# Two-layer trunk: pooling mixer, windowed sink attention, convolutional gated feed-forward, RMS norms

A Trainium2 kernel in Tile, and a series of changes to it. Each change is traced through the code, then its result is given.

The kernel keeps the residual `h` in eight feature-major tiles of 128 by 512 and runs the pooling layer, two halves of each feed-forward, the attention layer and the final norm over them. Most products are made from `F32R` high and low parts, three matmuls each in `mm3`, accumulating in one of eight PSUM banks that `bank` hands out in rings. In attention, `scores`, `transposed` and `weighted` form a software pipeline over 16 units of key head and query block, while `fill` slips query projections and output projections between them. The scalar, vector and GpSimd engines split operands and form the softmax, the scalar and vector engines evacuate PSUM, and weights stream in on the sync queue. Tiles of one tag share a fixed number of slots, and the scheduler derives semaphore waits from the reads and writes of tiles and banks.

## The reference

~~~python
import math
import jax
import jax.numpy as jnp
from jax import lax
import numpy as np
D_MODEL = 1024
BATCH = 1
SEQ = 512
DEPTH = 2
N_MIXERS = 2
N_POOL_LAYERS = (DEPTH + 1) // 2
N_ATTN_LAYERS = DEPTH // 2
POOL_WINDOWS = (2, 4, 8, 16)
N_POOL_GROUPS = len(POOL_WINDOWS)
POOL_GC = D_MODEL // N_POOL_GROUPS
HEAD_DIM = 64
N_HEADS = D_MODEL // HEAD_DIM
N_KV_HEADS = 4
N_GROUPS = N_HEADS // N_KV_HEADS
WINDOW = 128
BLOCK = 128
QKV_DIM = (N_HEADS + 2 * N_KV_HEADS) * HEAD_DIM
D_FF = 2816
CONV_W = 3
RMS_EPS = 1e-6
kernel_name = "hybrid_pool_swa_sink_alibi_convffn"
def rms_norm(x, g):
    xf = x.astype(jnp.float32)
    y = xf * lax.rsqrt(jnp.mean(xf * xf, axis=-1, keepdims=True) + RMS_EPS)
    return (y * g.astype(jnp.float32)).astype(x.dtype)
def alibi_slopes(n_heads):
    h = jnp.arange(1, n_heads + 1, dtype=jnp.float32)
    return jnp.exp2(-8.0 / n_heads * h)
def pool_mixer(h, w, b, scale):
    B, S, D = h.shape
    hf = h.astype(jnp.float32)
    csum = jnp.cumsum(hf, axis=1)
    t1 = jnp.arange(1, S + 1)
    outs = []
    for gi, win in enumerate(POOL_WINDOWS):
        sl = slice(gi * POOL_GC, (gi + 1) * POOL_GC)
        c = csum[..., sl]
        lo = jnp.pad(c, ((0, 0), (win, 0), (0, 0)))[:, :S]
        count = jnp.minimum(t1, win).astype(jnp.float32)
        mean = (c - lo) / count[None, :, None]
        outs.append(mean - hf[..., sl])
    p = jnp.stack(outs, axis=2).astype(h.dtype)
    y = jnp.einsum('bsgc,gcd->bsgd', p, w) + b
    return y.reshape(B, S, D) * scale
def swa_sink_attention(h, w_qkv, b_qkv, sinks, w_o):
    B, S, _ = h.shape
    nb = S // BLOCK
    qkv = h @ w_qkv + b_qkv
    q = qkv[..., :N_HEADS * HEAD_DIM].reshape(B, nb, BLOCK, N_KV_HEADS, N_GROUPS, HEAD_DIM)
    k = qkv[..., N_HEADS * HEAD_DIM:(N_HEADS + N_KV_HEADS) * HEAD_DIM].reshape(B, S, N_KV_HEADS, HEAD_DIM)
    v = qkv[..., (N_HEADS + N_KV_HEADS) * HEAD_DIM:].reshape(B, S, N_KV_HEADS, HEAD_DIM)
    def band(t):
        tp = jnp.pad(t, ((0, 0), (BLOCK, 0), (0, 0), (0, 0)))[:, :S]
        prev = tp.reshape(B, nb, BLOCK, N_KV_HEADS, HEAD_DIM)
        cur = t.reshape(B, nb, BLOCK, N_KV_HEADS, HEAD_DIM)
        return jnp.concatenate([prev, cur], axis=2)
    kb, vb = band(k), band(v)
    scores = jnp.einsum('bnqkgd,bnskd->bnkgqs', q, kb).astype(jnp.float32) * (HEAD_DIM ** -0.5)
    qi = jnp.arange(BLOCK)[:, None]
    kj = jnp.arange(2 * BLOCK)[None, :]
    dist = qi + BLOCK - kj
    key_pos = jnp.arange(nb)[:, None] * BLOCK - BLOCK + jnp.arange(2 * BLOCK)[None, :]
    mask = ((dist >= 0) & (dist < WINDOW))[None] & (key_pos >= 0)[:, None, :]
    slopes = alibi_slopes(N_HEADS).reshape(N_KV_HEADS, N_GROUPS)
    bias = -slopes[:, :, None, None] * dist.astype(jnp.float32)[None, None]
    scores = jnp.where(mask[None, :, None, None], scores + bias, -jnp.inf)
    sink = sinks.astype(jnp.float32).reshape(N_KV_HEADS, N_GROUPS)[None, None, :, :, None, None]
    m = jnp.maximum(jnp.max(scores, axis=-1, keepdims=True), sink)
    p = jnp.exp(scores - m)
    denom = jnp.sum(p, axis=-1, keepdims=True) + jnp.exp(sink - m)
    probs = (p / denom).astype(v.dtype)
    o = jnp.einsum('bnkgqs,bnskd->bnqkgd', probs, vb).reshape(B, S, N_HEADS * HEAD_DIM)
    return o @ w_o
def conv_glu_ffn(h, w_in, conv_w, conv_b, w_out):
    u = h @ w_in
    c = lax.conv_general_dilated(
        u, conv_w[:, None, :].astype(u.dtype), window_strides=(1,),
        padding=[(CONV_W - 1, 0)], dimension_numbers=('NWC', 'WIO', 'NWC'),
        feature_group_count=2 * D_FF) + conv_b
    a, g = c[..., :D_FF], c[..., D_FF:]
    return (a * jax.nn.silu(g)) @ w_out
def setup_inputs(seed: int = 0) -> dict:
    key = jax.random.key(seed)
    ks = jax.random.split(key, 16)
    f32 = jnp.float32
    nrm = lambda k, shape, s: jax.random.normal(k, shape, f32) * s
    return {
        "x": nrm(ks[0], (BATCH, SEQ, D_MODEL), 1.0),
        "pool_w": nrm(ks[1], (N_POOL_LAYERS, N_POOL_GROUPS, POOL_GC, POOL_GC), POOL_GC ** -0.5),
        "pool_b": nrm(ks[2], (N_POOL_LAYERS, N_POOL_GROUPS, POOL_GC), 0.02),
        "pool_scale": 1.0 + nrm(ks[3], (N_POOL_LAYERS, D_MODEL), 0.05),
        "attn_w_qkv": nrm(ks[4], (N_ATTN_LAYERS, D_MODEL, QKV_DIM), D_MODEL ** -0.5),
        "attn_b_qkv": nrm(ks[5], (N_ATTN_LAYERS, QKV_DIM), 0.02),
        "attn_sinks": nrm(ks[6], (N_ATTN_LAYERS, N_HEADS), 0.5),
        "attn_w_o": nrm(ks[7], (N_ATTN_LAYERS, N_HEADS * HEAD_DIM, D_MODEL), (N_HEADS * HEAD_DIM) ** -0.5),
        "norm_mix": 1.0 + nrm(ks[8], (DEPTH, D_MODEL), 0.05),
        "norm_ffn": 1.0 + nrm(ks[9], (DEPTH, D_MODEL), 0.05),
        "ffn_w_in": nrm(ks[10], (DEPTH, D_MODEL, 2 * D_FF), D_MODEL ** -0.5),
        "ffn_conv_w": nrm(ks[11], (DEPTH, CONV_W, 2 * D_FF), CONV_W ** -0.5),
        "ffn_conv_b": nrm(ks[12], (DEPTH, 2 * D_FF), 0.02),
        "ffn_w_out": nrm(ks[13], (DEPTH, D_FF, D_MODEL), D_FF ** -0.5),
        "norm_f": 1.0 + nrm(ks[14], (D_MODEL,), 0.05),
    }
def reference(x, pool_w, pool_b, pool_scale, attn_w_qkv, attn_b_qkv, attn_sinks, attn_w_o,
              norm_mix, norm_ffn, ffn_w_in, ffn_conv_w, ffn_conv_b, ffn_w_out, norm_f):
    h = x
    for i in range(DEPTH):
        hn = rms_norm(h, norm_mix[i])
        j = i // N_MIXERS
        if i % N_MIXERS == 0:
            mix = pool_mixer(hn, pool_w[j], pool_b[j], pool_scale[j])
        else:
            mix = swa_sink_attention(hn, attn_w_qkv[j], attn_b_qkv[j], attn_sinks[j], attn_w_o[j])
        h = h + mix
        hn = rms_norm(h, norm_ffn[i])
        h = h + conv_glu_ffn(hn, ffn_w_in[i], ffn_conv_w[i], ffn_conv_b[i], ffn_w_out[i])
    return rms_norm(h, norm_f)
_drawn_inputs = setup_inputs
def setup_inputs(seed=0):
    import zlib
    import numpy as np
    out = dict(_drawn_inputs(seed))
    spreads = {}
    factors = {'pool_b': 2.841, 'attn_b_qkv': 4.116, 'attn_sinks': 3.635, 'ffn_conv_b': 3.384}
    for name, (base, spread) in spreads.items():
        noise = np.random.default_rng([zlib.crc32(name.encode()), seed]).standard_normal(out[name].shape)
        drawn = base * np.exp(spread * noise) if base else spread * noise
        out[name] = jnp.asarray(drawn.astype(out[name].dtype))
    for name, factor in factors.items():
        out[name] = (out[name] * factor).astype(out[name].dtype)
    return out
~~~

## The kernel

This version passes the check below.

~~~python
from contextlib import ExitStack
import concourse.bass as bass
import concourse.tile as tile
from concourse import mybir
from concourse._compat import with_exitstack
from concourse.masks import make_identity
F32 = mybir.dt.float32
F32R = mybir.dt.float32r
I32 = mybir.dt.int32
AF = mybir.ActivationFunctionType
ALU = mybir.AluOpType
AX = mybir.AxisListType
P = 128
D = 1024
S = 512
NC = D // P
NT = S // P
WINDOWS = (2, 4, 8, 16)
BW = P + 16
FF = 2816
NF = FF // P
NFH = NF // 2
HD = 64
NH = 16
NKV = 4
EPS = 1e-6
MASKED = -1.0e32
V_PB = 0
V_PS = V_PB + NC
V_NM = V_PS + NC
V_NFF = V_NM + 2 * NC
V_NFIN = V_NFF + 2 * NC
V_BQKV = V_NFIN + NC
V_CW = V_BQKV + 12
V_CB = V_CW + 2 * 3 * 2 * NF
V_BV = V_CB + 2 * 2 * NF
V_SINK = V_BV + 256
NV = V_SINK + NH
@with_exitstack
def trunk(ctx: ExitStack, tc: tile.TileContext, x_tok, x_t, vecs, w_pool, w_kq, w_v, w_o, w_in, w_out, out_a, out_b):
    nc = tc.nc
    V, A, G, T = nc.vector, nc.scalar, nc.gpsimd, nc.tensor
    PSUM = bass.MemoryType.PSUM
    cst = ctx.enter_context(tc.tile_pool(name="cst", bufs=1))
    wp = ctx.enter_context(tc.tile_pool(name="wp", bufs=4))
    xp = ctx.enter_context(tc.tile_pool(name="xp", bufs=NC))
    sm = ctx.enter_context(tc.tile_pool(name="sm", bufs=2))
    def small(pool, n, words, dt=F32, **kw):
        return pool.tile([P, words], dt, **kw)[:, :n]
    pp = ctx.enter_context(tc.tile_pool(name="pp", bufs=1, space=PSUM))
    banks = [pp.tile([P, S], F32, name=f"bank{i}") for i in range(8)]
    rings = {}
    def bank(tag):
        rings[tag].append(rings[tag].pop(0))
        return banks[rings[tag][-1]]
    def mm3(ps, w, x, start, stop, **kw):
        (wh, wl), (xh, xl) = w, x
        T.matmul(ps, lhsT=wh, rhs=xh, start=start, stop=False, **kw)
        T.matmul(ps, lhsT=wh, rhs=xl, start=False, stop=False, **kw)
        T.matmul(ps, lhsT=wl, rhs=xh, start=False, stop=stop, **kw)
    def fetch(src, n, name):
        raw = wp.tile([P, 1024], F32, tag="raw", name=f"{name}_raw", bufs=3)
        nc.sync.dma_start(raw[:, :n], src)
        return raw
    def weights(src, n, name, eng=None, raw=None):
        raw = raw or fetch(src, n, name)
        h = wp.tile([P, 1024], F32R, tag="wh", name=f"{name}_h")
        l = wp.tile([P, 1024], F32R, tag="wl", name=f"{name}_l")
        A.activation(h[:, :n], raw[:, :n], AF.Copy)
        (eng or V).tensor_tensor(l[:, :n], raw[:, :n], h[:, :n].bitcast(F32), ALU.subtract)
        return h, l
    def part(w, k, m=P):
        return tuple(t[:, k * m : (k + 1) * m] for t in w)
    def in_weights(layer, j, s, eng=None, raw=None):
        return weights(w_in[layer, j, s], D, f"wi{layer}_{j}_{s}", eng, raw)
    def out_weights(layer, half, m):
        w = [
            weights(w_out[layer, half, m, :, a * P : b * P], (b - a) * P, f"wo{layer}_{half}_{m}_{a}")
            for a, b in ((0, 6), (6, NFH))
        ]
        return [part(w[k // 6], k % 6) for k in range(NFH)]
    def kept_weights(layer, half, m):
        res = []
        for a in range(0, NFH, 4):
            n = (min(a + 4, NFH) - a) * P
            raw = fetch(w_out[layer, half, m, :, a * P : a * P + n], n, f"wk{m}_{a}")
            h = xp.tile([P, S], F32R, tag="xh", name=f"wk{m}_{a}_h")
            l = xp.tile([P, S], F32R, tag="xl", name=f"wk{m}_{a}_l")
            A.activation(h[:, :n], raw[:, :n], AF.Copy)
            V.tensor_tensor(l[:, :n], raw[:, :n], h[:, :n].bitcast(F32), ALU.subtract)
            res += [part((h, l), k) for k in range(n // P)]
        return res
    eps = small(cst, 1, 32, name="eps")
    V.memset(eps, EPS)
    def load_root(x, name):
        A.activation(small(sm, 1, 32, tag="root", name=name), x, AF.Sqrt)
    load_root(eps, "root0")
    first = tc.tile_pool(name="first", bufs=1)
    fst = first.__enter__()
    xt = fst.tile([P, NT, D], F32, name="xt")
    for i in range(NT):
        nc.sync.dma_start(xt[:, i, :], x_tok[i * P : (i + 1) * P, :])
    vec = small(cst, NV, -(-NV // 64) * 64, name="vec")
    wpool_raw = [fst.tile([P, 1024], F32, name=f"wpool{g}_raw") for g in range(2)]
    for g in range(2):
        nc.sync.dma_start(wpool_raw[g], w_pool[:, g * 1024 : (g + 1) * 1024])
    nc.sync.dma_start(vec, vecs)
    h = [xp.tile([P, S], F32, tag="h", name=f"h{c}") for c in range(NC)]
    def col(i):
        return vec[:, i : i + 1]
    ident = cst.tile([P, P], F32, name="ident")
    make_identity(nc, ident)
    rc = small(fst, 16, 64, name="rc")
    for t in range(15):
        G.memset(rc[:, t : t + 1], 1.0 / (t + 1))
    band = fst.tile([P, 8, BW], F32, name="band")
    for edge in (True, False):
        for g, w in enumerate(WINDOWS):
            b = band[:, 4 * edge + g, :]
            G.memset(b, 1.0 / w)
            G.affine_select(b, b, [[1, BW]], ALU.is_ge, 0.0, base=0, channel_multiplier=-1)
            G.affine_select(b, b, [[-1, BW]], ALU.is_ge, 0.0, base=w - 1, channel_multiplier=1)
            G.affine_select(b, b, [[1, BW]], ALU.not_equal, 1.0 / w - 1.0, base=0, channel_multiplier=-1)
            if edge:
                f = b[:, : w - 1]
                G.affine_select(f, rc[:, : w - 1], [[1, w - 1]], ALU.is_ge, 0.0, base=0, channel_multiplier=-1)
                G.tensor_tensor(f, f, ident[:, : w - 1], ALU.subtract)
    ones = cst.tile([P, P], F32, name="ones")
    G.memset(ones, 1.0)
    def rsqrt_mean(dst, ssq, n, root=False):
        def tmp(k, dt=F32):
            return small(sm, n, 16, dt, tag=f"rs_{k}", name=f"rs_{k}", bufs=4)
        v = tmp("v")
        y = tmp("y")
        if root:
            A.activation(y, ssq, AF.Sqrt, bias=eps, scale=1.0 / D)
            V.tensor_scalar(v, ssq, -0.5 / D, -0.5 * EPS, ALU.mult, ALU.add)
            V.reciprocal(y, y)
        else:
            V.tensor_scalar(v, ssq, 1.0 / D, EPS, ALU.mult, ALU.add)
            sh = tmp("i", I32)
            V.tensor_scalar(sh, v.bitcast(I32), 1, None, ALU.logical_shift_right)
            V.tensor_scalar(y.bitcast(I32), sh, -1.0, float(0x5F3759DF), ALU.mult, ALU.add)
            V.tensor_scalar(v, v, -0.5, None, ALU.mult)
        t = tmp("t")
        steps = 1 if root else 3
        for it in range(steps):
            z = dst if it == steps - 1 else y
            if n == 1:
                V.scalar_tensor_tensor(t, y, y, v, ALU.mult, ALU.mult)
            else:
                V.tensor_tensor(t, y, y, ALU.mult)
                V.tensor_tensor(t, t, v, ALU.mult)
            V.scalar_tensor_tensor(z, t, 1.5, y, ALU.add, ALU.mult)
    class Norm:
        def __init__(self, name):
            self.name = name
            self.acc = None
        def square(self, c, lo, hi):
            sq = sm.tile([P, S], F32, tag="sq", name=f"{self.name}_sq{c}_{lo}")
            A.activation(sq[:, lo:hi], h[c][:, lo:hi], AF.Square)
            return sq
        def add(self, c, lo=0, hi=S, eng=G):
            if self.acc is None:
                self.acc = sm.tile([P, S], F32, tag="sqa", name=f"{self.name}_acc", bufs=1)
                A.activation(self.acc[:, lo:hi], h[c][:, lo:hi], AF.Square)
                return
            sq = self.square(c, lo, hi)
            eng.tensor_tensor(self.acc[:, lo:hi], self.acc[:, lo:hi], sq[:, lo:hi], ALU.add)
        def stats(self, ps, tiles=range(NT)):
            n = len(tiles)
            for i, j in enumerate(tiles):
                T.matmul(ps[:, 2 * i : 2 * i + 2], lhsT=self.acc[:, j * P : (j + 1) * P], rhs=ones[:, :2], start=True, stop=True)
            r = small(sm, NT, 32, tag="r", name=f"{self.name}_r")
            rsqrt_mean(r[:, :n], ps[:, : 2 * n].rearrange("p (a b) -> p a b", b=2)[:, :, 0], n)
            return r
        def spread(self, ps, r, tiles=range(NT)):
            dg = sm.tile([P, S], F32, tag="sq", name=f"{self.name}_d")
            for i, j in enumerate(tiles):
                sl = slice(j * P, (j + 1) * P)
                V.tensor_scalar(dg[:, sl], ident, r[:, i : i + 1], None, ALU.mult)
                T.matmul(ps[:, sl], lhsT=ones, rhs=dg[:, sl], start=True, stop=True)
            rb = sm.tile([P, S], F32, tag="rb", name=f"{self.name}_rb", bufs=1)
            lo, hi = tiles[0] * P, (tiles[-1] + 1) * P
            A.activation(rb[:, lo:hi], ps[:, lo:hi], AF.Copy)
            return rb
    def split_scaled(src, g, name):
        xh = xp.tile([P, S], F32R, tag="xh", name=f"{name}_h")
        xl = xp.tile([P, S], F32R, tag="xl", name=f"{name}_l")
        A.activation(xh, src, AF.Copy, scale=g)
        V.scalar_tensor_tensor(xl, src, g, xh.bitcast(F32), ALU.mult, ALU.subtract)
        return xh, xl
    def pool_mixer(norm, xs, ws):
        r0 = small(fst, NT, 32, name="r0")
        ss0 = small(fst, NT, 32, name="ss0")
        warm = small(fst, BW, 192, name="warm")
        V.memset(warm, 0.0)
        for i in range(12):
            T.matmul(banks[-1][:, :BW], lhsT=warm[:, :P], rhs=warm, start=True, stop=True)
        for i in range(NT):
            junk = fst.tile([P, D], F32, tag="junk", name=f"junk{i}")
            A.activation(junk, xt[:, i, :], AF.Square, accum_out=ss0[:, i : i + 1])
            rsqrt_mean(r0[:, i : i + 1], ss0[:, i : i + 1], 1, root=True)
            V.tensor_scalar(xt[:, i, :], xt[:, i, :], r0[:, i : i + 1], None, ALU.mult)
            n = min(BW, S - i * P)
            for c in range(NC):
                T.matmul(
                    banks[c][:, i * P : i * P + n],
                    lhsT=xt[:, i, c * P : (c + 1) * P],
                    rhs=band[:, (0 if i else 4) + c // 2, :n],
                    start=(i == 0),
                    stop=(i == NT - 1),
                    skip_group_check=True,
                )
        wpool = []
        for g in range(4):
            raw = wpool_raw[g // 2][:, (g % 2) * 512 : (g % 2 + 1) * 512]
            hh = fst.tile([P, 512], F32R, name=f"wpool{g}_h")
            ll = fst.tile([P, 512], F32R, name=f"wpool{g}_l")
            A.activation(hh, raw, AF.Copy)
            G.tensor_tensor(ll, raw, hh.bitcast(F32), ALU.subtract)
            wpool.append((hh, ll))
        pre = [(0, 1), (0, 0), (1, 1), (1, 0)]
        raws = [fetch(w_in[0, j, t], D, f"wi0_{j}_{t}") for j, t in pre[:3]] + [None]
        for c in range(NC):
            nc.sync.dma_start(h[c], x_t[:, c, :])
        pool_x = []
        for c in range(NC):
            pool_x.append(split_scaled(banks[c], col(V_NM + c), f"px{c}"))
            if c % 2:
                ws.append(in_weights(0, *pre[c // 2], G, raws[c // 2]))
        bs = small(cst, NC, 64, name="bs")
        V.tensor_tensor(bs, vec[:, V_PB : V_PB + NC], vec[:, V_PS : V_PS + NC], ALU.mult)
        for c in range(NC):
            A.activation(h[c], h[c], AF.Identity, bias=bs[:, c : c + 1])
            g = c // 2
            ps = bank("ps")
            for k in range(2):
                w = tuple(t[:, k * 256 + (c % 2) * P :][:, :P] for t in wpool[g])
                mm3(ps, w, pool_x[2 * g + k], k == 0, k == 1)
            V.scalar_tensor_tensor(h[c], ps, col(V_PS + c), h[c], ALU.mult, ALU.add)
            xs.append(split_scaled(h[c], col(V_NFF + c), f"f0x{c}"))
            norm.add(c)
    def conv_chunk(fp, layer, ps, rb, m, name):
        u = fp.tile([P, S], F32, tag="u", name=f"{name}_u", bufs=3)
        V.tensor_tensor(u, ps, rb, ALU.mult)
        cw = [col(V_CW + (layer * 3 + t) * 2 * NF + m) for t in range(3)]
        t = fp.tile([P, S], F32, tag="t", name=f"{name}_t", bufs=4)
        A.activation(t, u, AF.Identity, bias=col(V_CB + layer * 2 * NF + m), scale=cw[2])
        V.scalar_tensor_tensor(t[:, 1:], u[:, : S - 1], cw[1], t[:, 1:], ALU.mult, ALU.add)
        V.scalar_tensor_tensor(t[:, 2:], u[:, : S - 2], cw[0], t[:, 2:], ALU.mult, ALU.add)
        return t
    def mlp_in(fp, layer, half, xs, norm, rb, ws0=None):
        todo = [(j, s) for j in range(half * NFH, (half + 1) * NFH) for s in (1, 0)]
        groups = [[t] for t in todo] if rb is not None else [todo[:4]] + [[t] for t in todo[4:]]
        z, conv, pend, r = [], {}, [], None
        for group in groups:
            ws = ws0 or [in_weights(layer, j, s) for j, s in group]
            ws0 = None
            pss = [bank("ps") for j, s in group]
            for k in range(NC):
                for w, ps in zip(ws, pss):
                    mm3(ps, part(w, k), xs[k], k == 0, k == NC - 1)
            pend += zip(group, pss)
            if rb is None:
                if r is None:
                    r = norm.stats(bank("aux"))
                    continue
                rb = norm.spread(bank("aux"), r)
            for (j, s), ps in pend:
                conv[s] = conv_chunk(fp, layer, ps, rb, s * NF + j, f"c{layer}_{j}_{s}")
                if s == 1:
                    A.activation(conv[1], conv[1], AF.Silu)
                    continue
                zz = fp.tile([P, S], F32, tag="zz", name=f"zz{layer}_{j}")
                V.tensor_tensor(zz, conv[0], conv[1], ALU.mult)
                zh = fp.tile([P, S], F32R, tag="zh", name=f"zh{layer}_{j}", bufs=NFH + 2)
                zl = fp.tile([P, S], F32R, tag="zl", name=f"zl{layer}_{j}", bufs=NFH + 2)
                A.activation(zh, zz, AF.Copy)
                V.tensor_tensor(zl, zz, zh.bitcast(F32), ALU.subtract)
                z.append((zh, zl))
            pend = []
        return z, rb
    def mlp_out(layer, half, z, after):
        for m in range(NC):
            w = out_weights(layer, half, m)
            ps = bank("ps")
            for k in range(NFH):
                mm3(ps, w[k], z[k], k == 0, k == NFH - 1)
            V.tensor_tensor(h[m], ps, h[m], ALU.add)
            if after is not None:
                after(m)
    norm0, norm1, norm2, norm3 = (Norm(f"n{i}") for i in range(4))
    xs0, xs1, xs2 = [], [], []
    def after0(m):
        xs1.append(split_scaled(h[m], col(V_NM + NC + m), f"ax{m}"))
        norm1.add(m)
    rings.update(ps=[0, 1, 2, 3, 4, 5], aux=[6, 7])
    ws0 = []
    pool_mixer(norm0, xs0, ws0)
    first.__exit__(None, None, None)
    with tc.tile_pool(name="fp0", bufs=2) as fp:
        z, rb = mlp_in(fp, 0, 0, xs0, norm0, None, ws0)
        mlp_out(0, 0, z, None)
        z, rb = mlp_in(fp, 0, 1, xs0, None, rb)
        mlp_out(0, 1, z, after0)
    rings.update(t=[6, 7], s=[2, 3, 4], pj=[5, 0], av=[1])
    with tc.tile_pool(name="ap", bufs=2) as ap:
        dist = ap.tile([P, 2 * P], F32, name="dist", bufs=1)
        G.iota(dist, [[1, 2 * P]], base=-P, channel_multiplier=-1, allow_small_or_imprecise_dtypes=True)
        G.affine_select(dist, dist, [[-1, 2 * P]], ALU.is_ge, MASKED, base=P, channel_multiplier=1)
        G.affine_select(dist, dist, [[1, 2 * P]], ALU.is_gt, MASKED, base=0, channel_multiplier=-1)
        slopes = [2.0 ** (-8.0 / NH * (i + 1)) for i in range(NH)]
        qs = small(ap, NC, 32, name="qs", bufs=1)
        for i in range(NH):
            G.memset(qs[(i % 2) * HD : (i % 2 + 1) * HD, i // 2 : i // 2 + 1], HD**-0.5 / slopes[i])
        bqs = small(ap, NC, 32, name="bqs", bufs=1)
        V.tensor_tensor(bqs, vec[:, V_BQKV : V_BQKV + 8], qs, ALU.mult)
        vh = ap.tile([P, NT, 9 * HD], F32R, name="vh", bufs=1)
        vl = ap.tile([P, NT, 9 * HD], F32R, name="vl", bufs=1)
        for t in (vh, vl):
            G.memset(t.bitcast(F32), 0.0)
        nsink = small(ap, NH, 64, name="nsink", bufs=1)
        V.tensor_scalar(nsink, vec[:, V_SINK : V_SINK + NH], -1.0, None, ALU.mult)
        def proj(i, ps, ks=range(NC), w=None):
            w = w or weights(w_kq[i], D, f"kq{i}", G if i > 3 else V)
            for k in ks:
                mm3(ps, part(w, k), xs1[k], k == 0, k == NC - 1)
            return w
        kps = [bank("t") for c in range(2)]
        kw = [weights(w_kq[i], D, f"kq{i}") for i in range(2)]
        w0 = weights(w_kq[2], D, "kq2")
        wv = [weights(w_v[:, :1024], 1024, "wv0")]
        for k in range(NC):
            for c in range(2):
                proj(c, kps[c], [k], kw[c])
        r = norm1.stats(bank("av"))
        qps = bank("pj")
        proj(2, qps, w=w0)
        rb = norm1.spread(bank("s"), r)
        wv.append(weights(w_v[:, 1024:], 1024, "wv1"))
        vps = [bank("s") for a in range(2)]
        for j in range(NT):
            for k in range(NC):
                xk = tuple(t[:, j * P : (j + 1) * P] for t in xs1[k])
                wk = part(wv[k // 4], k % 4, 256)
                mm3(vps[j // 2][:, (j % 2) * 256 : (j % 2 + 1) * 256], xk, wk, k == 0, k == NC - 1)
        ku = []
        for c in range(2):
            u = ap.tile([P, S], F32, name=f"ku{c}", bufs=1)
            V.tensor_tensor(u, kps[c], rb, ALU.mult)
            V.tensor_scalar(u, u, col(V_BQKV + 8 + c), None, ALU.add)
            ku.append(u)
        def keys(n):
            src = slice((n % 2) * HD, (n % 2 + 1) * HD)
            dst = slice((1 - n % 2) * HD, (2 - n % 2) * HD)
            u = ku[n // 2]
            kh = ap.tile([P, S], F32R, tag="kh", name=f"kh{n}")
            kl = ap.tile([P, S], F32R, tag="kl", name=f"kl{n}")
            A.activation(kh[src], u[src], AF.Copy)
            V.tensor_tensor(kl[src], u[src], kh[src].bitcast(F32), ALU.subtract)
            A.activation(kh[dst], u[src], AF.Copy)
            V.tensor_copy(kl[dst], kl[src].bitcast(F32))
            return kh, kl
        def queries(c, ps):
            u = sm.tile([P, S], F32, tag="sq", name=f"q{c}_u")
            V.tensor_tensor(u, ps, rb, ALU.mult)
            A.activation(u, u, AF.Identity, scale=qs[:, c : c + 1], bias=bqs[:, c : c + 1])
            res = []
            for par in range(2):
                src = slice(par * HD, (par + 1) * HD)
                dst = slice((1 - par) * HD, (2 - par) * HD)
                t = ap.tile([P, S], F32R, tag="q", name=f"q{c}_{par}", bufs=8)
                A.activation(t[src], u[src], AF.Copy)
                V.tensor_tensor(t[dst], u[src], t[src].bitcast(F32), ALU.subtract)
                res.append(t)
            return res
        key = {0: keys(0)}
        q = {0: queries(0, qps)}
        qps = bank("pj")
        proj(3, qps)
        for j in range(NT):
            ps = vps[j // 2][:, (j % 2) * 256 : (j % 2 + 1) * 256]
            vv = ap.tile([P, 256], F32, tag="vv", name=f"vv{j}", bufs=1)
            V.scalar_tensor_tensor(vv, ps, r[:, j : j + 1], vec[:, V_BV : V_BV + 256], ALU.mult, ALU.add)
            dh, dl = (t[:, j, : 8 * HD].rearrange("p (n z d) -> p n z d", n=4, z=2)[:, :, 1, :] for t in (vh, vl))
            v4 = vv.rearrange("p (n d) -> p n d", n=4)
            A.activation(dh, v4, AF.Copy)
            V.tensor_tensor(dl, v4, dh.bitcast(F32), ALU.subtract)
        q[1] = queries(1, qps)
        oh = ap.tile([P, NC, S], F32R, name="oh", bufs=1)
        ol = ap.tile([P, NC, S], F32R, name="ol", bufs=1)
        wo_w, wo_ps = {}, {}
        def fill_q(c):
            st = {}
            for k in range(NC):
                if k == 0:
                    st["ps"] = bank("pj")
                    st["w"] = None
                st["w"] = proj(2 + c, st["ps"], [k], st["w"])
                if k == NC - 1:
                    q[c] = queries(c, st["ps"])
                yield
        def wo_steps(m, ks):
            for k in ks:
                mm3(wo_ps[m], part(wo_w[m], k), (oh[:, k, :], ol[:, k, :]), k == 0, k == NC - 1)
                yield
        def fill_wo(m, tag, ks):
            if m not in wo_w:
                wo_w[m] = weights(w_o[m], D, f"wo{m}", G if m < 4 else V)
                wo_ps[m] = bank(tag)
            yield from wo_steps(m, ks)
        def work():
            for c in range(2, NC):
                for _ in fill_q(c):
                    yield 0
            for m, ks in ((0, range(4)), (1, range(4)), (0, range(4, 6)), (1, range(4, 6))):
                yield 2 * ks.stop
                for _ in fill_wo(m, "pj", ks):
                    yield 2 * ks.stop
            for m in range(2, 4):
                yield NU
                for _ in fill_wo(m, "s", range(6)):
                    yield NU
        units = [(n, b) for n in range(NKV) for b in range(NT)]
        NU = len(units)
        todo = work()
        need, done = [0], [0]
        def fill(upto, have):
            while done[0] < upto and need[0] <= have:
                need[0] = next(todo, 100)
                done[0] += 1
        def scores(n, b):
            w = P if b == 0 else 2 * P
            neg = small(ap, 4, 32, tag="neg", name=f"neg{n}{b}", bufs=3)
            den = small(ap, 4, 16, tag="den", name=f"den{n}{b}", bufs=3)
            es = small(ap, 4, 16, tag="es", name=f"es{n}{b}", bufs=3)
            sink = nsink[:, 4 * n : 4 * n + 4]
            kk = max(b - 1, 0) * P
            sc = []
            for pr in range(2):
                ps = bank("s")
                st = ap.tile([P, 2, 2 * P], F32, tag="sc", name=f"sc{n}{b}{pr}", bufs=6)
                for par in range(2):
                    o = ps[:, par * 256 : par * 256 + 256]
                    qt = q[2 * n + pr][par][:, b * P : (b + 1) * P]
                    for x, kt in enumerate(key[n]):
                        T.matmul(o, lhsT=qt, rhs=kt[:, kk : kk + 256], start=x == 0, stop=x == 1)
                for par in range(2):
                    i = 2 * pr + par
                    V.tensor_tensor_reduce(
                        out=st[:, par, :w],
                        in0=ps[:, par * 256 : par * 256 + w],
                        in1=dist[:, 2 * P - w :],
                        scale=-slopes[4 * n + i],
                        scalar=sink[:, i : i + 1],
                        op0=ALU.add,
                        op1=ALU.min,
                        accum_out=neg[:, i : i + 1],
                    )
                sc.append(st)
            G.tensor_tensor(es, neg, sink, ALU.subtract)
            heads = [sc[i // 2][:, i % 2, :w] for i in range(4)]
            for i, t in enumerate(heads):
                A.activation(t, t, AF.Exp, bias=neg[:, i : i + 1], scale=-1.0, accum_out=den[:, i : i + 1])
            A.activation(es, es, AF.Exp)
            V.tensor_tensor(den, den, es, ALU.add)
            V.reciprocal(den, den)
            for i, t in enumerate(heads):
                G.tensor_scalar(t, t, den[:, i : i + 1], 1.0, ALU.mult, ALU.mult)
            return sc
        def transposed(n, b, sc):
            pt = []
            for kb in range(1 if b == 0 else 2):
                ps = bank("t")
                for i in range(4):
                    T.transpose(ps[:, i * P : (i + 1) * P], sc[i // 2][:, i % 2, kb * P : (kb + 1) * P], ident)
                th = ap.tile([P, S], F32R, tag="th", name=f"th{n}{b}{kb}")
                tl = ap.tile([P, S], F32R, tag="tl", name=f"tl{n}{b}{kb}")
                A.activation(th, ps, AF.Copy)
                V.tensor_tensor(tl, ps, th.bitcast(F32), ALU.subtract)
                pt.append((th, tl))
            return pt
        def weighted(n, b, pt):
            ps = bank("av")[:, : 2 * P]
            steps = [(kb, par) for kb in range(len(pt)) for par in range(2)]
            for i, (kb, par) in enumerate(steps):
                j = b - len(pt) + 1 + kb
                c0 = (2 * n + 1) * HD - par * HD
                vw = tuple(t[:, j, c0 : c0 + P] for t in (vh, vl))
                px = tuple(t.rearrange("p (a z q) -> p a z q", a=2, z=2)[:, :, par, :] for t in pt[kb])
                mm3(ps, vw, px, i == 0, i == len(steps) - 1)
            p2 = ps.rearrange("p (a q) -> p a q", a=2)
            dh, dl = (t[:, 2 * n : 2 * n + 2, b * P : (b + 1) * P] for t in (oh, ol))
            A.activation(dh, p2, AF.Copy)
            V.tensor_tensor(dl, p2, dh.bitcast(F32), ALU.subtract)
        RATE = 4
        sc, pt = {}, {}
        for i in range(NU + 3):
            base = i * RATE
            have = max(i - 3, 0) if i < NU else NU
            if i < NU:
                n, b = units[i]
                if b == 0:
                    fill(2 * n * NC, 0)
                sc[i] = scores(n, b)
                if b == 2 and n + 1 < NKV:
                    key[n + 1] = keys(n + 1)
            fill(base + 2 * RATE / 3, have)
            if 0 <= i - 3 < NU:
                weighted(*units[i - 3], pt.pop(i - 3))
                have += 1
            if 0 <= i - 2 < NU:
                pt[i - 2] = transposed(*units[i - 2], sc.pop(i - 2))
            fill(base + RATE, have)
        fill(1000, NU)
        for m in range(NC):
            for _ in fill_wo(m, "t", range(6, NC) if m in wo_w else range(NC)):
                pass
            V.tensor_tensor(h[m], wo_ps[m], h[m], ALU.add)
            xs2.append(split_scaled(h[m], col(V_NFF + NC + m), f"f1x{m}"))
            norm2.add(m)
    HS = S // 2
    with tc.tile_pool(name="fp1", bufs=2) as fp:
        rings.update(ps=[5, 0, 1, 2, 3, 4], aux=[6, 7])
        z, rb = mlp_in(fp, 1, 0, xs2, norm2, None)
        mlp_out(1, 0, z, None)
        z, rb = mlp_in(fp, 1, 1, xs2, None, rb)
        rings.update(y=[6, 7], aux=[4, 5])
        tok = [[banks[2 * j + a] for a in range(2)] for j in range(2)]
        hg = [fp.tile([P, S], F32, tag="hg", name=f"hg{m}", bufs=NC) for m in range(NC)]
        def chunk(m, w, lo, hi):
            ps = bank("y")[:, lo:hi]
            for k in range(NFH):
                mm3(ps, w[k], tuple(t[:, lo:hi] for t in z[k]), k == 0, k == NFH - 1)
            V.tensor_tensor(h[m][:, lo:hi], ps, h[m][:, lo:hi], ALU.add)
            if hi == HS or m < NC - 1:
                scale_chunk(m, lo, hi)
        def scale_chunk(m, lo, hi):
            A.activation(hg[m][:, lo:hi], h[m][:, lo:hi], AF.Copy, scale=col(V_NFIN + m))
        def turn(m):
            for j in range(2):
                o = tok[j][m // 4][:, (m % 4) * P : (m % 4 + 1) * P]
                T.transpose(o, hg[m][:, HS + j * P : HS + (j + 1) * P], ident)
        NB = NC - 3
        for m in range(NB):
            chunk(m, out_weights(1, 1, m), 0, S)
            norm3.add(m)
            if m:
                turn(m - 1)
            else:
                load_root(norm3.acc[:, :1], "root1")
        w = {m: (kept_weights if m == NB else out_weights)(1, 1, m) for m in range(NB, NC)}
        for m in range(NB, NC):
            chunk(m, w[m], 0, HS)
            norm3.add(m, 0, HS)
            if m == NB:
                turn(NB - 1)
        for m in range(NB, NC):
            chunk(m, w[m], HS, S)
            if m == NB:
                ra = norm3.stats(bank("aux"), range(2))
            elif m == NB + 1:
                rb = norm3.spread(bank("aux"), ra, range(2))
                turn(NB)
                for c in range(NC):
                    o = fp.tile([P, HS], F32, tag="o", name=f"o{c}", bufs=4)
                    G.tensor_tensor(o, hg[c][:, :HS], rb[:, :HS], ALU.mult)
                    nc.sync.dma_start(out_a[c], o)
            if m < NC - 1:
                norm3.add(m, HS, S, V)
        turn(NC - 2)
        sq = norm3.square(NC - 1, HS, S)
        scale_chunk(NC - 1, HS, S)
        ps = bank("aux")
        for x, t in enumerate((norm3.acc, sq)):
            for j in range(2):
                T.matmul(
                    ps[:, 2 * j : 2 * j + 2],
                    lhsT=t[:, HS + j * P : HS + (j + 1) * P],
                    rhs=ones[:, :2],
                    start=x == 0 and j == 0,
                    stop=x == 1,
                    skip_group_check=True,
                )
        turn(NC - 1)
        r = small(sm, NT, 32, tag="r", name="n3b_r")
        for j in range(2):
            rsqrt_mean(r[:, j : j + 1], ps[:, 2 * j : 2 * j + 1], 1, root=True)
        for j in range(2):
            for a in range(2):
                o = fp.tile([P, S], F32, tag="ob", name=f"ob{j}{a}", bufs=4)
                if a:
                    A.activation(o, tok[j][a], AF.Copy, scale=r[:, j : j + 1])
                else:
                    V.tensor_scalar(o, tok[j][a], r[:, j : j + 1], None, ALU.mult)
                nc.sync.dma_start(out_b[j * P : (j + 1) * P, a * S : (a + 1) * S], o)
def kernel(**inputs):
    import numpy as np
    import concourse.bacc as bacc
    from concourse.bass_utils import run_bass_kernel_spmd
    a = {k: np.asarray(v) for k, v in inputs.items()}
    def cols(v):
        v = v.reshape(-1, v.shape[-1] // P, P)
        return v.transpose(2, 0, 1).reshape(P, -1)
    b_qkv = a["attn_b_qkv"][0]
    vecs = np.concatenate(
        [
            cols(a["pool_b"].reshape(1, D)),
            cols(a["pool_scale"]),
            cols(a["norm_mix"]),
            cols(a["norm_ffn"]),
            cols(a["norm_f"].reshape(1, D)),
            cols(b_qkv.reshape(1, -1)),
            cols(a["ffn_conv_w"].reshape(6, 2 * FF)),
            cols(a["ffn_conv_b"]),
            np.broadcast_to(b_qkv[None, -256:], (P, 256)),
            np.broadcast_to(a["attn_sinks"], (P, NH)),
        ],
        axis=1,
    )
    def tiles(w, k, m):
        n = w.shape[1] // m
        return w.reshape(k, P, n, m).transpose(2, 1, 0, 3).reshape(n, P, k * m)
    x = a["x"][0]
    w_qkv = a["attn_w_qkv"][0]
    kq = tiles(w_qkv[:, :1280], NC, P)
    w_in = np.stack([tiles(w, NC, P).reshape(2, NF, P, D).transpose(1, 0, 2, 3) for w in a["ffn_w_in"]])
    w_out = np.stack([np.stack([tiles(w[i * FF // 2 : (i + 1) * FF // 2], NFH, P) for i in range(2)]) for w in a["ffn_w_out"]])
    arrays = {
        "x_tok": x,
        "x_t": x.reshape(S, NC, P).transpose(2, 1, 0),
        "vecs": vecs,
        "w_pool": a["pool_w"][0].reshape(4, 2, P, 256).transpose(2, 0, 1, 3).reshape(P, 2048),
        "w_kq": np.concatenate([kq[8:], kq[:8]]),
        "w_v": tiles(w_qkv[:, 1280:], NC, 256)[0],
        "w_o": tiles(a["attn_w_o"][0], NC, P),
        "w_in": w_in,
        "w_out": w_out,
    }
    arrays = {k: np.ascontiguousarray(v) for k, v in arrays.items()}
    nc = bacc.Bacc("TRN2", target_bir_lowering=False, num_devices=1)
    args = [nc.dram_tensor(k, v.shape, mybir.dt.from_np(v.dtype), kind="ExternalInput").ap() for k, v in arrays.items()]
    out_a = nc.dram_tensor("out_a", (NC, P, S // 2), F32, kind="ExternalOutput").ap()
    out_b = nc.dram_tensor("out_b", (S // 2, D), F32, kind="ExternalOutput").ap()
    with tile.TileContext(nc) as tc:
        trunk(tc, *args, out_a, out_b)
    r = run_bass_kernel_spmd(nc, [arrays], core_ids=[0])
    a, b = (np.asarray(r.results[0][k]) for k in ("out_a", "out_b"))
    return np.concatenate([a.reshape(D, S // 2).T, b], axis=0).reshape(1, S, D)
~~~

## The check

Each version is built for the chip and then run in the instruction-level simulator with its race detector on. The run must end, and the outputs must be finite and agree with the reference within bounds. A version can fail by a data race (a PSUM bank conflict among them), a semaphore race, a deadlock, NaN or inf, wrong values, a read of memory that it has not written, or a refusal by the build. The simulator fills memory that was never written with NaN and refuses most reads of bytes that still belong to an earlier tile. Tile gives a tile its slot at its first write; tiles of one tag take their slots in the order in which the code first writes them, while other ready work may be reordered; a deadlock over slots is found when the kernel is built.

## Change 1, to the kernel above

~~~diff
--- before.py
+++ after.py
@@ -351,30 +351,27 @@
             V.tensor_tensor(u, kps[c], rb, ALU.mult)
             V.tensor_scalar(u, u, col(V_BQKV + 8 + c), None, ALU.add)
             ku.append(u)
-        def keys(n):
-            src = slice((n % 2) * HD, (n % 2 + 1) * HD)
-            dst = slice((1 - n % 2) * HD, (2 - n % 2) * HD)
-            u = ku[n // 2]
-            kh = ap.tile([P, S], F32R, tag="kh", name=f"kh{n}")
-            kl = ap.tile([P, S], F32R, tag="kl", name=f"kl{n}")
-            A.activation(kh[src], u[src], AF.Copy)
-            V.tensor_tensor(kl[src], u[src], kh[src].bitcast(F32), ALU.subtract)
-            A.activation(kh[dst], u[src], AF.Copy)
-            V.tensor_copy(kl[dst], kl[src].bitcast(F32))
-            return kh, kl
+        def keys(c):
+            res = []
+            kh = ap.tile([P, S], F32R, tag="kh", name=f"kh{c}")
+            kl = ap.tile([P, S], F32R, tag="kl", name=f"kl{c}")
+            A.activation(kh, ku[c], AF.Copy)
+            V.tensor_tensor(kl, ku[c], kh.bitcast(F32), ALU.subtract)
+            for t, tag in ((kh, "ksh"), (kl, "ksl")):
+                x = ap.tile([P, S], F32R, tag=tag, name=f"{tag}{c}")
+                for a in range(2):
+                    nc.sync.dma_start(x[a * HD : (a + 1) * HD], t[(1 - a) * HD : (2 - a) * HD])
+                res.append((t, x))
+            return res
         def queries(c, ps):
             u = sm.tile([P, S], F32, tag="sq", name=f"q{c}_u")
             V.tensor_tensor(u, ps, rb, ALU.mult)
             A.activation(u, u, AF.Identity, scale=qs[:, c : c + 1], bias=bqs[:, c : c + 1])
-            res = []
-            for par in range(2):
-                src = slice(par * HD, (par + 1) * HD)
-                dst = slice((1 - par) * HD, (2 - par) * HD)
-                t = ap.tile([P, S], F32R, tag="q", name=f"q{c}_{par}", bufs=8)
-                A.activation(t[src], u[src], AF.Copy)
-                V.tensor_tensor(t[dst], u[src], t[src].bitcast(F32), ALU.subtract)
-                res.append(t)
-            return res
+            th = ap.tile([P, S], F32R, tag="qh", name=f"q{c}_h", bufs=4)
+            tl = ap.tile([P, S], F32R, tag="ql", name=f"q{c}_l", bufs=4)
+            A.activation(th, u, AF.Copy)
+            V.tensor_tensor(tl, u, th.bitcast(F32), ALU.subtract)
+            return th, tl
         key = {0: keys(0)}
         q = {0: queries(0, qps)}
         qps = bank("pj")
@@ -450,7 +447,7 @@
                     i = 2 * pr + par
                     V.tensor_tensor_reduce(
                         out=st[:, par, :w],
-                        in0=ps[:, par * 256 : par * 256 + w],
+                        in0=ps[par][:, pr * 256 : pr * 256 + w],
                         in1=dist[:, 2 * P - w :],
                         scale=-slopes[4 * n + i],
                         scalar=sink[:, i : i + 1],
@@ -504,8 +501,8 @@
                 if b == 0:
                     fill(2 * n * NC, 0)
                 sc[i] = scores(n, b)
-                if b == 2 and n + 1 < NKV:
-                    key[n + 1] = keys(n + 1)
+                if b == 0 and n == 0:
+                    key[1] = keys(1)
             fill(base + 2 * RATE / 3, have)
             if 0 <= i - 3 < NU:
                 weighted(*units[i - 3], pt.pop(i - 3))
~~~

The change makes `keys` split a whole `ku` tile and copy its swapped halves by DMA, makes `queries` return whole high and low tiles, and edits the score read and key schedule. Two things are to be checked: whether the `dma_start` calls from `nc.sync` are legal for the F32R tiles they name, and whether `scores` indexes `key`, `q` and `ps` in the forms those names now have.

`kh`, `kl` and both `x` tiles are created as `F32R`, and the slices in `nc.sync.dma_start(x[a * HD : (a + 1) * HD], t[(1 - a) * HD : (2 - a) * HD])` keep that dtype on both sides. The Trainium skill's page "DMA: Bandwidth & Descriptors" says that a float32r source is read as float32, so a float32r destination always casts, and that only DMAs issued from GpSimd may cast. `nc.sync` issues hardware-generated DMAs. The first of them, with `a` of 0 while `key = {0: keys(0)}` is traced, is a cast on a queue that cannot cast, so the build stops there.

`scores` does not fit the new forms either. `key[n]` is a list of two pairs, so `for x, kt in enumerate(key[n])` binds `kt` to a Python tuple, and `kt[:, kk : kk + 256]` cannot index it. `ps[par]` also indexes the one bank returned by `ps = bank("s")`. These lines are first reached by `scores(0, 0)` in the unit loop, after `keys(0)`, so the DMA is met first.

Verdict: the build refuses it.

Result: the version was refused by the build.

~~~text
ValueError: only gpsimd can initiate dmas that cast (dtypes that differ, or float32r to float32r), but attempted to cast in_=AP(tensor=Tile(name='kh0_3293', shape=VecI64([128, 512]), dtype=dt.float32r, base_partition=0, manual_sbuf_range=None, manual_base_name=None, donated_from=None), offset=32768, ap=[[512, 64], [1, 512]], const_val=None, runtime_checks=(), dep_tracking_offset=None) to out=AP(tensor=Tile(name='ksh0_3297', shape=VecI64([128, 512]), dtype=dt.float32r, base_partition=0, manual_sbuf_range=None, manual_base_name=None, donated_from=None), offset=0, ap=[[512, 64], [1, 512]], const_val=None, runtime_checks=(), dep_tracking_offset=None)
  line 644, in kernel: trunk(tc, *args, out_a, out_b)
  line 375, in trunk: key = {0: keys(0)}
  line 363, in keys: nc.sync.dma_start(x[a * HD : (a + 1) * HD], t[(1 - a) * HD : (2 - a) * HD])
~~~

## Change 2, to the kernel above

~~~diff
--- before.py
+++ after.py
@@ -347,21 +347,22 @@
                 mm3(vps[j // 2][:, (j % 2) * 256 : (j % 2 + 1) * 256], xk, wk, k == 0, k == NC - 1)
         ku = []
         for c in range(2):
-            u = ap.tile([P, S], F32, name=f"ku{c}", bufs=1)
+            u = ap.tile([P, S], F32, tag=("th", "tl")[c], name=f"ku{c}")
             V.tensor_tensor(u, kps[c], rb, ALU.mult)
             V.tensor_scalar(u, u, col(V_BQKV + 8 + c), None, ALU.add)
             ku.append(u)
-        def keys(n):
-            src = slice((n % 2) * HD, (n % 2 + 1) * HD)
-            dst = slice((1 - n % 2) * HD, (2 - n % 2) * HD)
-            u = ku[n // 2]
-            kh = ap.tile([P, S], F32R, tag="kh", name=f"kh{n}")
-            kl = ap.tile([P, S], F32R, tag="kl", name=f"kl{n}")
-            A.activation(kh[src], u[src], AF.Copy)
-            V.tensor_tensor(kl[src], u[src], kh[src].bitcast(F32), ALU.subtract)
-            A.activation(kh[dst], u[src], AF.Copy)
-            V.tensor_copy(kl[dst], kl[src].bitcast(F32))
-            return kh, kl
+        def keys(c):
+            res = []
+            kh = ap.tile([P, S], F32R, tag="kh", name=f"kh{c}")
+            kl = ap.tile([P, S], F32R, tag="kl", name=f"kl{c}")
+            A.activation(kh, ku[c], AF.Copy)
+            V.tensor_tensor(kl, ku[c], kh.bitcast(F32), ALU.subtract)
+            for t, tag in ((kh, "ksh"), (kl, "ksl")):
+                x = ap.tile([P, S], F32R, tag=tag, name=f"{tag}{c}")
+                for a in range(2):
+                    nc.sync.dma_start(x[a * HD : (a + 1) * HD].bitcast(F32), t[(1 - a) * HD : (2 - a) * HD].bitcast(F32))
+                res.append((t, x))
+            return res
         def queries(c, ps):
             u = sm.tile([P, S], F32, tag="sq", name=f"q{c}_u")
             V.tensor_tensor(u, ps, rb, ALU.mult)
@@ -438,19 +439,26 @@
             sink = nsink[:, 4 * n : 4 * n + 4]
             kk = max(b - 1, 0) * P
             sc = []
+            ps = [bank("s") for par in range(2)]
             for pr in range(2):
-                ps = bank("s")
+                for x, (y, z) in enumerate(((0, 0), (1, 0), (0, 1))):
+                    for par in range(2):
+                        rows = slice(par * HD, (par + 1) * HD)
+                        T.matmul(
+                            ps[par][:, pr * 256 : pr * 256 + 256],
+                            lhsT=q[2 * n + pr][y][rows, b * P : (b + 1) * P],
+                            rhs=key[n // 2][z][(par + n) % 2][rows, kk : kk + 256],
+                            start=pr == 0 and x == 0,
+                            stop=x == 2,
+                            skip_group_check=True,
+                        )
+            for pr in range(2):
                 st = ap.tile([P, 2, 2 * P], F32, tag="sc", name=f"sc{n}{b}{pr}", bufs=6)
-                for par in range(2):
-                    o = ps[:, par * 256 : par * 256 + 256]
-                    qt = q[2 * n + pr][par][:, b * P : (b + 1) * P]
-                    for x, kt in enumerate(key[n]):
-                        T.matmul(o, lhsT=qt, rhs=kt[:, kk : kk + 256], start=x == 0, stop=x == 1)
                 for par in range(2):
                     i = 2 * pr + par
                     V.tensor_tensor_reduce(
                         out=st[:, par, :w],
-                        in0=ps[:, par * 256 : par * 256 + w],
+                        in0=ps[par][:, pr * 256 : pr * 256 + w],
                         in1=dist[:, 2 * P - w :],
                         scale=-slopes[4 * n + i],
                         scalar=sink[:, i : i + 1],
@@ -504,8 +512,8 @@
                 if b == 0:
                     fill(2 * n * NC, 0)
                 sc[i] = scores(n, b)
-                if b == 2 and n + 1 < NKV:
-                    key[n + 1] = keys(n + 1)
+                if b == 0 and n == 0:
+                    key[1] = keys(1)
             fill(base + 2 * RATE / 3, have)
             if 0 <= i - 3 < NU:
                 weighted(*units[i - 3], pt.pop(i - 3))
~~~

The change puts `ku` under the `th` and `tl` tags, builds keys per pair with DMA-swapped copies, and computes scores by three matmuls over 64 rows per head. Two things are to be checked: whether `q[2 * n + pr][y][rows]` holds part `y` of head `par` as `queries` writes it, and whether pool `ap` with `ksh` and `ksl` added fits in SBUF.

`queries` writes its two tiles by head: tile `par` takes the high part of head `par` in rows `src` and that head's low part in the other half, `dst`. `scores` reads them by part, with `lhsT=q[2 * n + pr][y][rows, b * P : (b + 1) * P]`. For `par` 1 and `y` 0 this is rows 64 to 127 of tile 0, the low part of head 0; for `par` 0 and `y` 1 it is the low part of head 1. The place fails, but only in values that exist once instructions execute.

The pools are laid out earlier, during the build. In KiB per partition `ap` holds `oh` and `ol` 32, `vh` and `vl` 18, `q` 16, `sc` 12, `th` and `tl` 8 with `ku` inside them, `kh` and `kl` 8, `ksh` and `ksl` 8, `dist` and `vv` 2, small tiles 1.25. That is 105.25. `xp` 48, `wp` 44, `sm` 9.5 and `cst` 4.125 stay open. The total is 210.875, and the Trainium skill's SBUF page gives about 208 usable, so `ap` cannot be placed.

Verdict: the build refuses it.

Result: the version was refused by the build.

~~~text
ValueError: Not enough space for pool "ap" with 105.25 kb per partition, max_allocated=0 in MemoryType.SB. There was 102.21875 kb per partition left
  Pool allocated at kernel.py:308
  line 655, in kernel: trunk(tc, *args, out_a, out_b)
~~~

## Change 3, to the kernel above

~~~diff
--- before.py
+++ after.py
@@ -351,17 +351,18 @@
             V.tensor_tensor(u, kps[c], rb, ALU.mult)
             V.tensor_scalar(u, u, col(V_BQKV + 8 + c), None, ALU.add)
             ku.append(u)
-        def keys(n):
-            src = slice((n % 2) * HD, (n % 2 + 1) * HD)
-            dst = slice((1 - n % 2) * HD, (2 - n % 2) * HD)
-            u = ku[n // 2]
-            kh = ap.tile([P, S], F32R, tag="kh", name=f"kh{n}")
-            kl = ap.tile([P, S], F32R, tag="kl", name=f"kl{n}")
-            A.activation(kh[src], u[src], AF.Copy)
-            V.tensor_tensor(kl[src], u[src], kh[src].bitcast(F32), ALU.subtract)
-            A.activation(kh[dst], u[src], AF.Copy)
-            V.tensor_copy(kl[dst], kl[src].bitcast(F32))
-            return kh, kl
+        def keys(c):
+            res = []
+            kh = ap.tile([P, S], F32R, tag="kh", name=f"kh{c}")
+            kl = ap.tile([P, S], F32R, tag="kl", name=f"kl{c}")
+            A.activation(kh, ku[c], AF.Copy)
+            V.tensor_tensor(kl, ku[c], kh.bitcast(F32), ALU.subtract)
+            for t, tag in ((kh, "ksh"), (kl, "ksl")):
+                x = ap.tile([P, S], F32R, tag=tag, name=f"{tag}{c}")
+                for a in range(2):
+                    nc.sync.dma_start(x[a * HD : (a + 1) * HD].bitcast(F32), t[(1 - a) * HD : (2 - a) * HD].bitcast(F32))
+                res.append((t, x))
+            return res
         def queries(c, ps):
             u = sm.tile([P, S], F32, tag="sq", name=f"q{c}_u")
             V.tensor_tensor(u, ps, rb, ALU.mult)
@@ -438,19 +439,26 @@
             sink = nsink[:, 4 * n : 4 * n + 4]
             kk = max(b - 1, 0) * P
             sc = []
+            ps = [bank("s") for par in range(2)]
             for pr in range(2):
-                ps = bank("s")
+                for x, (y, z) in enumerate(((0, 0), (1, 0), (0, 1))):
+                    for par in range(2):
+                        rows = slice(par * HD, (par + 1) * HD)
+                        T.matmul(
+                            ps[par][:, pr * 256 : pr * 256 + 256],
+                            lhsT=q[2 * n + pr][y][rows, b * P : (b + 1) * P],
+                            rhs=key[n // 2][z][(par + n) % 2][rows, kk : kk + 256],
+                            start=pr == 0 and x == 0,
+                            stop=x == 2,
+                            skip_group_check=True,
+                        )
+            for pr in range(2):
                 st = ap.tile([P, 2, 2 * P], F32, tag="sc", name=f"sc{n}{b}{pr}", bufs=6)
-                for par in range(2):
-                    o = ps[:, par * 256 : par * 256 + 256]
-                    qt = q[2 * n + pr][par][:, b * P : (b + 1) * P]
-                    for x, kt in enumerate(key[n]):
-                        T.matmul(o, lhsT=qt, rhs=kt[:, kk : kk + 256], start=x == 0, stop=x == 1)
                 for par in range(2):
                     i = 2 * pr + par
                     V.tensor_tensor_reduce(
                         out=st[:, par, :w],
-                        in0=ps[:, par * 256 : par * 256 + w],
+                        in0=ps[par][:, pr * 256 : pr * 256 + w],
                         in1=dist[:, 2 * P - w :],
                         scale=-slopes[4 * n + i],
                         scalar=sink[:, i : i + 1],
@@ -504,8 +512,8 @@
                 if b == 0:
                     fill(2 * n * NC, 0)
                 sc[i] = scores(n, b)
-                if b == 2 and n + 1 < NKV:
-                    key[n + 1] = keys(n + 1)
+                if b == 0 and n == 0:
+                    key[1] = keys(1)
             fill(base + 2 * RATE / 3, have)
             if 0 <= i - 3 < NU:
                 weighted(*units[i - 3], pt.pop(i - 3))
~~~

The change builds keys per pair with DMA-swapped copies in `ksh` and `ksl`, and computes scores by three matmuls over 64 rows per head into one bank per `par`. Two things are to be checked: whether pool `ap` with the added tiles fits in SBUF beside the other open pools, and whether `q[2 * n + pr][y][rows]` holds part `y` of head `par` as `queries` writes it.

Pool `ap` opens while `cst`, `wp`, `xp` and `sm` are open. Per partition `wp` takes 12 KiB of `raw` and 16 each of `wh` and `wl`, `xp` takes three tags of eight 2 KiB slots, `sm` 9.5 and `cst` 4.125: 44 + 48 + 9.5 + 4.125 = 105.625. Within `ap`, `oh` and `ol` take 32, `vh` and `vl` 18, the eight `q` slots 16, `sc` 12, `th` and `tl` 8, `kh` and `kl` 8, `ku0` and `ku1` 4, `dist` and `vv` 2, small tiles 1.25, which is 101.25. `ksh` and `ksl`, two slots of 2 KiB each, add 8 and make 109.25. The sum of 214.875 exceeds the roughly 208 KiB that a partition has for tiles, so the build cannot place the pool.

The query read is a second fault. `queries` keeps both parts of head `par` in tile `par`, so `q[2 * n + pr][0]` has the low part of head 0 in rows 64 to 127, where `scores` takes the high part of head 1. That would appear only in executed values, and the layout is settled first.

Verdict: the build refuses it.

Result: the version was refused by the build.

~~~text
ValueError: Not enough space for pool "ap" with 109.25 kb per partition, max_allocated=0 in MemoryType.SB. There was 102.21875 kb per partition left
  Pool allocated at kernel.py:308
  line 655, in kernel: trunk(tc, *args, out_a, out_b)
~~~
